# A change to a kernel

A Trainium2 kernel in raw Bass. Each change is traced through the code before it is run; then its result is given, and at the end why.

## The inputs

From the reference program:

~~~python
D_MODEL = 1024
BATCH = 1
SEQ = 512
DEPTH = 2
DEC_BATCH = 8
DEC_SEQ = 8
PAST_LEN = 2048
PAGE_SIZE = 128
HEAD_DIM = 64
A_HEADS = 8
A_KV_HEADS = 2
IDX_HEADS = 8
IDX_DIM = 64
TOPK_MAX = 256
B_HEADS = 8
C_HEADS = 8
C_KV_HEADS = 4
D_FF = 4 * D_MODEL
ROPE_THETA = 10000.0
NORM_EPS = 1e-6
SUBLN_EPS = 1e-5
Q_BLOCK = 128
A_Q_W = A_HEADS * HEAD_DIM
A_KV_W = A_KV_HEADS * HEAD_DIM
IDX_Q_W = IDX_HEADS * IDX_DIM
B_W = B_HEADS * HEAD_DIM
AB_SECTIONS = (A_Q_W, A_KV_W, A_KV_W, IDX_Q_W, IDX_DIM, IDX_HEADS, B_W, B_W, B_W)
AB_IN_W = A_Q_W + 2 * A_KV_W + IDX_Q_W + IDX_DIM + IDX_HEADS + 3 * B_W
AB_OUT_W = A_Q_W + B_W
C_Q_W = C_HEADS * 2 * HEAD_DIM
C_KV_W = C_KV_HEADS * 2 * HEAD_DIM
C_IN_W = C_Q_W + 2 * C_KV_W
kernel_name = 'hybrid_dsa_stickbreak_diffattn_step'
~~~

The reference program's inputs, by name, type and shape:

~~~text
x_prompt: float32 [1, 512, 1024]
x_sample: float32 [8, 8, 1024]
cache_a_k: float32 [1, 160, 128, 2, 64]
cache_a_v: float32 [1, 160, 128, 2, 64]
cache_a_kidx: float32 [1, 160, 128, 64]
cache_b_k: float32 [1, 160, 128, 8, 64]
cache_b_v: float32 [1, 160, 128, 8, 64]
cache_c_k: float32 [1, 160, 128, 4, 128]
cache_c_v: float32 [1, 160, 128, 4, 128]
page_table: int32 [8, 16]
norm_mix_pre: float32 [2, 1024]
norm_mix_post: float32 [2, 1024]
norm_ffn_pre: float32 [2, 1024]
norm_ffn_post: float32 [2, 1024]
w_in_ab: float32 [1, 1024, 2888]
w_out_ab: float32 [1, 1024, 1024]
w_in_c: float32 [1, 1024, 2048]
w_out_c: float32 [1, 1024, 1024]
c_lambda_q1: float32 [1, 64]
c_lambda_k1: float32 [1, 64]
c_lambda_q2: float32 [1, 64]
c_lambda_k2: float32 [1, 64]
c_subln: float32 [1, 128]
w_up: float32 [2, 1024, 4096]
w_down: float32 [2, 4096, 1024]
~~~

## The kernel

This version passes the check below. Parts that the changes do not touch are left out, as marked.

~~~python
import math
from contextlib import ExitStack
import concourse.bass as bass
import numpy as np
from concourse import mybir
F32 = mybir.dt.float32
I32 = mybir.dt.int32
ALU = mybir.AluOpType
ACT = mybir.ActivationFunctionType
AX = mybir.AxisListType
ds = bass.ds
P = 128
# ... lines 13 to 63 left out
CONST = [("ones", 128), ("ident", 128), ("rot", 128), ("zeros", 128), ("cos", T), ("sin", T),
# ... lines 65 to 69 left out
CW = 0
# ... lines 71 to 73 left out
def constants():
# ... lines 75 to 77 left out
    put("ident", np.eye(P))
# ... lines 79 to 114 left out
def trunk(nc, x_t, weights, w_v_ab, gains, subln, lambdas, const, pages, kidx, kv_ab, kv_c,
          y_t, ak_t, ik_t, bk_t, v_ab, ck_t, v_c):
    with ExitStack() as ctx:
        def sb(name, width, dt=F32):
            return ctx.enter_context(nc.sbuf_tensor(name, [P, width], dt))
        def sem(name):
            return ctx.enter_context(nc.semaphore(name))
        n_phys = kidx.shape[0]
        cst = sb("cst", CW)
        C = {n: cst[:, COFF[n]:COFF[n] + w] for n, w in CONST}
# ... lines 125 to 188 left out
        ps_all = ctx.enter_context(nc.psum_tensor("ps", [P, 4096], F32))
        ps = [ps_all[:, i * 1024:(i + 1) * 1024] for i in range(4)]
        banks = ps_all[:].rearrange("p (b x) -> p b x", b=8)[:, :, 0:TH]
# ... lines 192 to 227 left out
        PH = {"I": {n: sem(f"pI_{n}") for n in ("qk", "read", "soft")}}
        for kind in ("AB", "C"):
            PH[kind] = {n: sem(f"p{kind}_{n}") for n in
                        ("qk", "read", "max", "exp", "soft", "turned", "turn_out", "pv", "out")}
        SM = {}
        for kind in ("ab", "c"):
            SM[kind] = {n: sem(f"s{kind}_{n}") for n in
                        ("staged", "cleared", "queries", "pen_all", "qk", "out_a", "out_b", "max", "prob", "sp1", "sp2", "sp3", "prob_b", "turned",
# ... lines 236 to 381 left out
        def _(sp):
            n0 = COFF["rot"]
            sp.dma_start(cst[:, 0:n0], const[:, 0:n0]).then_inc(loads0, 16)
# ... lines 385 to 389 left out
            sp.dma_start(cst[:, n0:CW], const[:, n0:CW]).then_inc(loads, 16)
# ... lines 391 to 411 left out
        def _(pool):
# ... lines 413 to 458 left out
        def _(pe):
# ... lines 460 to 662 left out
                    rows = slice(64 * s, 64 * s + 64)
                    pe.matmul(ps[k % 2][:, s * 512:s * 512 + w], qk[rows, IQ + chunk, i * P:(i + 1) * P],
                              qk[rows, IK, 0:w], start=True, stop=True).then_inc(PH["I"]["qk"], 1)
            def i_sample(p):
                if p == 0:
                    pe.wait_ge(i_staged, 1)
                else:
                    pe.wait_ge(i_relu, 2 * p)
                pe.wait_ge(kidx_landed[p], 16 * (PAGES if p < 2 else 2 * PAGES))
                if p < 2:
                    pe.wait_ge(kidx_landed_pool[p], 16 * PAGES)
                for h in range(2):
                    for s in range(2):
                        for r in range(2):
                            rows, out = slice(64 * r, 64 * r + 64), slice(64 * (r ^ s), 64 * (r ^ s) + 64)
                            pe.matmul(ps[2 + s][out, h * 512:(h + 1) * 512], qz8[s][rows, p, 64 * r:64 * r + 64],
                                      kx[s][rows, p * 1024 + h * 512:p * 1024 + (h + 1) * 512], start=True, stop=True).then_inc(i_qk, 1)
            def i_new(k):
                pe.wait_ge(PH["I"]["read"], k - 1)
                for b in range(NB):
                    mm = pe.matmul(ps[k % 2][:, b * NS:(b + 1) * NS], qz8[b % 2][:, b // 2], qk[:, IK, SEQ:T], start=True, stop=True)
                mm.then_inc(PH["I"]["qk"], 2)
            pe.wait_ge(loads0, 32)
            first_stats()
            rotate_i = rotate(O_AB, 0, qk)
            def after_i(j, jstat, static):
                if j == 1:
                    pe.wait_ge(loads, 48)
                rotate_i(j, jstat, static)
                if j == 2:
                    pe.wait_ge(iw_b, 1)
                    for t in range(4):
                        pe.transpose(ps[3][:, t * 8:(t + 1) * 8], iw_t[:, t * P:(t + 1) * P], C["ident"][0:8, 0:8])
                    pe.matmul(ps[3][:, 512:512 + NS], C["expand"][0:8, :], iw_t[:, SEQ:T], start=True, stop=True).then_inc(iw_a, 1)
            dense(G_AB, O_AB, N_I, hs, peel=N_I, after=after_i, h0=0)
            rotate_i(N_I, N_I, True)
            pe.wait_ge(dense_out, N_I)
            pe.wait_ge(rope_done, 2)
            for what in ORDER_I:
                if what == "N":
                    i_new(AT_NEW)
                elif what[0] == "P":
                    i_prompt(int(what[1:]))
                else:
                    i_sample(int(what[1:]))
            pe.wait_ge(i_relu, NB)
            pe.wait_ge(PH["I"]["read"], AT_NEW + 1)
            for slot in range(2):
                pe.sem_inc(kv_free[slot], 4)
            parts = [(ps[2], 0, 0, 512), (ps[2], 512, 512, 512), (ps[3], 0, HALF, NS)]
            for n, (t, lo, at, w) in enumerate(parts):
                for s in range(2):
                    for p in range(NB // 2):
                        mm = pe.matmul(t[32 * p:32 * p + 32, lo:lo + w], wz[:, 2 * p + s], relu8[2 * p + s][:, at:at + w],
                                       start=(s == 0), stop=(s == 1))
                        if n == 2 and s == 1:
                            mm.then_inc(i_add, 1)
            pe.wait_ge(PH["I"]["read"], len(UNITS_I) + 1)
            def rotate_a(j, jstat, static):
                c = j - ROT_A
                if c > AK - AQ:
                    return
                if j == AT_V:
                    pe.wait_ge(pen_ready, 1)
                    token_major(0, wv, 640, 16)
                if j == AT_V + 1:
                    pe.wait_ge(vtok_out, 5)
                    for slot in range(2, KVR):
                        pe.sem_inc(kv_free[slot], 4)
                if c < 0:
                    return
                pe.wait_ge(dense_out, N_I + c + 1)
                if c >= 2:
                    pe.wait_ge(rope_read, c - 1)
                for h in range(2):
                    mm = pe.matmul(ps[2 + c % 2][:, h * 512:h * 512 + TH], C["rot"], qk[:, AQ + c, h * TH:(h + 1) * TH],
                                   start=True, stop=True)
                mm.then_inc(rot_done, 1)
            dense(G_AB + N_I, O_AB + N_I, N_AB - N_I, hs, peel=N_AB - N_I, after=rotate_a)
            pe.wait_ge(rope_read, 5)
# ... lines 743 to 748 stand in the diff
                    pe.wait_ge(ph["read"], t)
                for s in range(2):
                    rows = slice(64 * s, 64 * s + 64)
                    mm = pe.matmul(ps[0][:, s * 512:s * 512 + w], qk[rows, qc_, i * P:(i + 1) * P], qk[rows, kc_, 0:w],
                                   start=True, stop=(t < UNITS_A))
                    if t < UNITS_A:
                        mm.then_inc(ph["qk"], 1)
                if t >= UNITS_A:
                    for s in range(2):
                        pe.matmul(ps[0][:, s * 512 + i * P:s * 512 + w], C["ident"], C["strict"],
                                  start=False, stop=True).then_inc(ph["qk"], 1)
            def q_turn(t, r):
                qc_, kc_, vc_, oc_, i, u, w = unit_ab(t)
                if r >= len(heads_turned(t)):
                    return
                if r == 0:
                    pe.wait_ge(ph["soft"], t + 1)
                if t:
                    pe.wait_ge(ph["turn_out"], rounds_to(t) + r)
                elif r:
                    pe.wait_ge(ph["turn_out"], r)
                for n, s in enumerate(heads_turned(t)[r]):
                    for j in range(i + 1):
                        out = ps[1][:, n * w + j * P:n * w + (j + 1) * P]
                        if t < UNITS_A:
                            mm = pe.matmul(out, sp_ab[:, u, s * 512 + j * P:s * 512 + (j + 1) * P], dg_a[u][:, s * P:(s + 1) * P],
                                           start=True, stop=True)
                        else:
                            mm = pe.transpose(out, qk[:, AQ + 2 * u + s, j * P:(j + 1) * P], C["ident"])
                mm.then_inc(ph["turned"], 1)
# ... lines 779 to 784 stand in the diff
                    for s in range(2):
                        mm = pe.matmul(ps[1][64 * s:64 * s + 64, 512:640], vt[:, j, vc_ + 64 * s:vc_ + 64 * s + 64],
                                       tp_ab[:, u, s * 512 + j * P:s * 512 + (j + 1) * P], start=(j == 0), stop=(j == i))
                        if j == i:
                            mm.then_inc(ph["pv"], 1)
            def key_group(p, g, e):
                if g == 4:
                    return qk[:, AK, SEQ:T], [qk[:, BK + c, SEQ:T] for c in range(4)]
                slot = 2 * (g % 2) + e
                pe.wait_ge(kv_landed[slot], uses_k0(p) * 64 + 64 * (g // 2 + 1))
                keys = kv_ring[:, slot].rearrange("p (n x) -> p n x", n=GP)
# ... lines 796 to 809 stand in the diff
                    ka, kb = key_group(p, g, e)
                    for o in range(2):
                        r = 64 * e + 32 * o
                        pe.matmul(ps[2][r:r + 32, 0:w], qz_a[:, e, 32 * o:32 * o + 32], ka, start=False, stop=True).then_inc(sm["qk"], 1)
            def keys_b(p, g):
                w = 512 if g < 4 else NS
                if p * 5 + g:
                    pe.wait_ge(sm["out_b"], p * 5 + g)
                for e in range(2):
                    ka, kb = key_group(p, g, e)
                    for c in ((2, 3, 0, 1), (0, 1, 2, 3))[e]:
                        mm = pe.matmul(ps[2][32 * c:32 * c + 32, 512:512 + w], qz_b[:, e, 32 * c:32 * c + 32], kb[c],
                                       start=(e == 0), stop=(e == 1))
                        if g < 4:
                            mm.then_inc(kv_free[2 * (g % 2) + e], 1)
                        elif e == 1:
                            mm.then_inc(sm["new_b"], 1)
            def turn(p, g, src, prob, out, count):
                if g == 0:
                    pe.wait_ge(prob, p + 1)
                if count:
                    pe.wait_ge(out, count)
                for j in range(4 * g, min(4 * g + 4, 17)):
                    mm = pe.transpose(ps[3][:, (j % 4) * P:(j % 4 + 1) * P], src[:, j * P:(j + 1) * P], C["ident"])
                mm.then_inc(sm["turned"], 1)
            def turn_a(p, g):
                turn(p, g, s_a, sm["prob"], sm["turn_b"], p * 5 + g)
            def turn_b(p, g):
                turn(p, g, z_b, sm["prob_b"], sm["turn_a"], p * 5 + g + 1)
            def values(p, g):
                if g == 0:
                    if p:
                        pe.wait_ge(sm["done"], p)
                    pe.matmul(ps[3][:, 512:832], C["zeros"], cst[:, 0:320], start=True, stop=False)
                pe.wait_ge(sm["turn_a"], p * 5 + g + 1)
                pe.wait_ge(sm["turn_b"], p * 5 + g + 1)
                for e in range(2):
                    slot = 2 * (g % 2) + e
                    if g < 4:
                        pe.wait_ge(kv_landed[slot], uses_v0(p) * 64 + 64 * (g // 2 + 1))
                    for pp in range(4 if g < 4 else 1):
                        t = 4 * g + pp
                        row = kv_ring[:, slot, pp * 640:(pp + 1) * 640] if g < 4 else vt[:, 4, 0:640]
                        for o in range(2):
                            r = 64 * e + 32 * o
                            pe.matmul(ps[3][r:r + 32, 512:576], pt_a[:, t * P + r:t * P + r + 32], row[:, 64 * o:64 * o + 64],
                                      start=False, stop=False)
                        for c in ((2, 3, 0, 1), (0, 1, 2, 3))[e]:
                            mm = pe.matmul(ps[3][32 * c:32 * c + 32, 576 + P * e:576 + P * (e + 1)], pt_b[:, t * P + 32 * c:t * P + 32 * c + 32],
                                           row[:, P * (c + 1):P * (c + 2)], start=False, stop=(t == 16 and e == 1))
                            if g < 4 and pp == 3:
                                mm.then_inc(kv_free[slot], 1)
                            if g == 4 and e == 1:
                                mm.then_inc(sm["pv"], 1)
            def pick(p):
                pe.wait_ge(sm["weighed"], p + 1)
                pe.matmul(ps[3][:, 512:576], om[:, 0:P], C["sel_a"], start=True, stop=True)
                for e in range(2):
                    mm = pe.matmul(ps[3][:, 576:640], om[:, P * (e + 1):P * (e + 2)], C["sel_b"], start=(e == 0), stop=(e == 1))
                mm.then_inc(sm["picked"], 1)
            for t in range(STEPS_AB):
                p, q = t // 8, t % 8
                if t < UNITS_AB:
                    q_scores(t)
                if 2 <= t < UNITS_AB + 2:
                    q_turn(t - 2, 0)
                if q == 1 and p >= 2:
                    pick(p - 2)
                if q < 5 and p:
                    turn_a(p - 1, q)
                if q < 5 and p < 4:
                    keys_a(p, q)
                if 2 <= t < UNITS_AB + 2:
                    q_turn(t - 2, 1)
                if q < 5 and p:
                    turn_b(p - 1, q)
                if q < 5 and p < 4:
                    keys_b(p, q)
                if p:
                    for g in ({4: (0,), 5: (1,), 6: (2,), 7: (3, 4)} if p < 4 else {2: (0,), 3: (1,), 4: (2,), 5: (3, 4)}).get(q, ()):
# ... lines 890 to 900 left out
                        pe.wait_ge(merged, layer * MERGES + 5 * j + 3)
                        norm_stats(2 * layer + 1)
                down(layer)
            block_tail(0, G_OUT0, O_OUT0, G_UP0, O_UP0)
            def c_product(i, which):
                g = G_C + 2 + 2 * i
                first, second = wring[:, g % RING], wring[:, (g + 1) % RING]
                w, y = {P1: (first[:, 0:4], quad(hs, 0, 0)), P2: (first[:, 4:8], quad(hs, 1, 0)), P5: (scc[:, 0], tcc[:, 0]),
                        P6: (scc[:, 1], tcc[:, 1]), P7: (second[:, 0:4], tcc[:, 2]), P4: (second[:, 4:8], tcc[:, 3]),
                        P3: (scc[:, 2], quad(hs, 1, 1))}[which]
                if which in (P5, P6, P7, P3):
                    pe.wait_ge(cw_sums, 4 * i + {P5: 1, P6: 2, P7: 3, P3: 4}[which])
                if i == 0 and which in (P5, P6, P4):
                    pe.wait_ge(ch_sums, {P5: 1, P6: 3, P4: 4}[which])
                for k in range(4):
                    mm = pe.matmul(banks[:, which], w[:, k], y[:, k], start=(k == 0), stop=(k == 3))
                    if k == 0 and which == P3:
                        mm.then_inc(w_used, 2)
                mm.then_inc(c_prod, 1)
            def c_rotate(j, which):
                if (j, which) not in ROPE_NO:
                    return
                r = ROPE_NO[j, which]
                if r >= 4:
                    pe.wait_ge(c_merged, 5 * (r // 4))
                if r:
                    pe.wait_ge(c_read, r)
                pe.matmul(banks[:, 7], C["rot"], thalf(qc[:, r // 2], r % 2), start=True, stop=True).then_inc(c_rot, 1)
            def c_pair(j):
                g = G_C + 2 + 2 * j
                for n in range(2):
                    pe.wait_ge(w_landed[(g + n) % RING], 16 * ((g + n) // RING + 1))
                pe.wait_ge(dense_out, O_C + 1) if j == 0 else pe.wait_ge(c_kept, j)
                c_product(j, P1)
                c_rotate(j, P1)
                pe.wait_ge(dense_out, O_C + 2) if j == 0 else pe.wait_ge(c_merged, 5 * j - 1)
                c_product(j, P2)
                c_rotate(j, P2)
                c_product(j, P5)
                c_rotate(j, P5)
                c_product(j, P6)
                if j == 1:
                    pe.wait_ge(c_merged, 5)
                    norm_stats(2, tokens=True)
                    pe.wait_ge(rstd_ready, 3)
                c_product(j, P7)
                c_rotate(j, P7)
                if j:
                    pe.wait_ge(c_merged, 5 * j)
                c_product(j, P4)
                c_rotate(j, P4)
                c_product(j, P3)
            def turn_values(t, b0):
                m = P if t < 4 else NS
                for b in range(b0, b0 + 2):
                    mm = pe.transpose(ps_all[0:m, 512 * V_BANK[t] + P * b:512 * V_BANK[t] + P * (b + 1)],
                                      v_raw[:, b, t * P:t * P + m], C["ident"])
                if b0:
                    mm.then_inc(vtok_ready, 1)
            opening(1, G_C, O_C)
            for j in range(C_PAIRS):
                c_pair(j)
            pe.wait_ge(c_merged, 5 * C_PAIRS - 1)
            for t in range(3):
                turn_values(t, 0)
            pe.wait_ge(c_read, ROPES)
            turn_values(3, 0)
            pe.wait_ge(c_merged, 5 * C_PAIRS)
            turn_values(4, 0)
            for t in range(5):
                turn_values(t, 2)
            pe.wait_ge(c_roped, ROPES)
            cph, sm = PH["C"], SM["c"]
            def p_scores(n):
                body, chunk, i, u, w = unit_c(n)
                if n:
                    pe.wait_ge(cph["exp"], n)
                for s in range(2):
                    rows = slice(64 * s, 64 * s + 64)
                    pe.matmul(ps[0][:, s * 512:s * 512 + w], qc[rows, chunk, i * P:(i + 1) * P], qc[rows, 8 + body, 0:w],
# ... lines 981 to 989 stand in the diff
            def p_sums(n):
                body, chunk, i, u, w = unit_c(n)
                pe.wait_ge(cph["turn_out"], n + 1)
                if n:
                    pe.wait_ge(cph["out"], n)
                for j in range(i + 1):
                    mm = pe.matmul(ps[1][:, 512:640], vtc[:, j, body * P:(body + 1) * P], tp_c[:, u, j * P:(j + 1) * P],
                                   start=(j == 0), stop=(j == i))
                mm.then_inc(cph["pv"], 1)
            def c_keys(b, g):
                n = b * 5 + g
                w = 512 if g < 4 else NS
                lo = (n % 2) * 512
                if g == 0:
                    pe.wait_ge(sm["staged"], b + 1)
                if n >= 2:
                    pe.wait_ge(sm["out_a"], n - 1)
                if g < 4:
                    pe.wait_ge(kv_landed[g], uses_k(b) * 64 + 64)
                    slot = kv_ring[:, g, 0:GP * 512].rearrange("p (n x) -> p n x", n=GP)
                    kc = [slot[:, :, P * c:P * (c + 1)] for c in range(4)]
                else:
                    kc = [qc[:, 8 + c, SEQ:T] for c in range(4)]
                for c in range(4):
                    pe.matmul(ps[2][32 * c:32 * c + 32, lo:lo + w], qz_c[:, b % 2, 32 * c:32 * c + 32], kc[c],
                              start=True, stop=True).then_inc(kv_free[g] if g < 4 else sm["qk"], 1)
            def c_turn(b, n):
                if n == 0:
                    pe.wait_ge(sm["prob"], b + 1)
                if b * 5 + n >= 1:
                    pe.wait_ge(sm["turn_a"], b * 5 + n)
                for j in range(4 * n, min(4 * n + 4, 17)):
                    mm = pe.transpose(ps[3][:, (j % 4) * P:(j % 4 + 1) * P], s_c[:, b % 2, j * P:(j + 1) * P], C["ident"])
                mm.then_inc(sm["turned"], 1)
            def c_values(b, g):
                e = b % 2
                if g == 0 and b:
                    pe.wait_ge(sm["done"], b)
                pe.wait_ge(sm["turn_a"], b * 5 + g + 1)
                if g < 4:
                    pe.wait_ge(kv_landed[g], uses_v(b) * 64 + 64)
                for pp in range(4 if g < 4 else 1):
                    t = 4 * g + pp
                    row = kv_ring[:, g, pp * 512:(pp + 1) * 512] if g < 4 else vtc[:, 4, :]
                    for c in range(4):
                        mm = pe.matmul(ps[3][32 * c:32 * c + 32, 512:640], pt_c[:, e, t * P + 32 * c:t * P + 32 * c + 32],
                                       row[:, P * c:P * (c + 1)], start=(t == 0), stop=(t == 16))
                        if g < 4 and pp == 3:
                            mm.then_inc(kv_free[g], 1)
                        if g == 4:
                            mm.then_inc(sm["pv"], 1)
            def c_pick(b):
                pe.wait_ge(sm["weighed"], b + 1)
                pe.matmul(ps[3][:, 512:576], om_c[:, b % 2], C["sel_c"], start=True, stop=True).then_inc(sm["picked"], 1)
            def sub_prompt(j):
                pe.wait_ge(sub_sq, 2 * j + 2)
                pe.wait_ge(cph["exp"], UNITS_C) if j == 0 else pe.wait_ge(sub_rstd, j)
                for e in range(2):
                    mm = pe.matmul(ps[0][:, e * 512:(e + 1) * 512], C["ones"], sub_b[j % 3][:, e * 512:(e + 1) * 512], start=True, stop=True)
                mm.then_inc(sub_stat, 1)
            for n in range(STEPS_C):
                b, quarter = n // 4, n % 4
                if 2 <= n < UNITS_C + 2:
                    p_turn(n - 2)
                if n < UNITS_C:
                    p_scores(n)
                if n == 0:
                    pe.wait_ge(vtok_out, 10)
                if quarter == 0 and b < NB:
                    c_keys(b, 0)
                    c_keys(b, 1)
                if quarter == 0 and b:
                    c_turn(b - 1, 0)
                if quarter == 1 and b >= 2:
                    c_pick(b - 2)
                if quarter == 1 and b:
                    c_turn(b - 1, 1)
                if quarter == 1 and b < NB:
                    for g in range(2, 5):
                        c_keys(b, g)
                if quarter == 1 and b:
                    c_turn(b - 1, 2)
                if quarter == 2 and b:
                    c_turn(b - 1, 3)
                    c_values(b - 1, 0)
                    c_values(b - 1, 1)
                if quarter == 3 and b:
                    c_turn(b - 1, 4)
                    c_values(b - 1, 2)
                    c_values(b - 1, 3)
                    c_values(b - 1, 4)
                if 2 <= n < UNITS_C + 2:
                    p_sums(n - 2)
# ... lines 1083 to 1088 stand in the diff
            block_tail(1, G_OUT1, O_OUT1, G_UP1, O_UP1)
            half_stats(3, 1)
        @block.scalar
        def _(act):
            def rstd_of(ni, tokens=False):
                act.wait_ge(stat_done, ni)
                if tokens:
                    act.activation(small[:, 24:28], ps[3][:, 900:904], ACT.Ln, bias=eps, scale=1.0 / D)
                    act.activation(small[0:NS, 28:29], ps[3][0:NS, 904:905], ACT.Ln, bias=eps[0:NS], scale=1.0 / D)
                act.activation(two(rstd[:, 0:T]), halves(ps[3]), ACT.Ln, bias=eps, scale=1.0 / D)
                act.drain()
                if tokens:
                    act.activation(small[:, 24:28], small[:, 24:28], ACT.Exp, scale=-0.5)
                    act.activation(small[0:NS, 28:29], small[0:NS, 28:29], ACT.Exp, scale=-0.5)
                act.activation(rstd[:, 0:T], rstd[:, 0:T], ACT.Exp, scale=-0.5).then_inc(rstd_ready, 1)
            def first_norm():
                for k in range(KD):
                    if k % 2 == 0:
                        act.wait_ge(x_landed[k // 2], 16)
                    if k >= 2:
                        act.wait_ge(sq0_used, k - 1)
                    act.activation(sqs[:, k % 2], xs[:, k], ACT.Square).then_inc(sq0_ready, 1)
                act.wait_ge(sq0_used, KD)
                act.activation(two(rstd[:, 0:T]), halves(ps[3]), ACT.Ln, bias=eps, scale=1.0 / D)
                act.drain()
                act.activation(rstd[:, 0:T], rstd[:, 0:T], ACT.Exp, scale=-0.5).then_inc(rstd_ready, 1)
            def factor(c, h):
                act.wait_ge(stat_half, 2 * c + h + 1)
                act.activation(thalf(rstd, h), ps[3][:, h * 512:h * 512 + TH], ACT.Ln, bias=eps, scale=1.0 / D)
                act.drain()
                act.activation(thalf(rstd, h), thalf(rstd, h), ACT.Exp, scale=-0.5).then_inc(rstd_half, 1)
            def gained(c, h, k0, k1):
                for k in range(k0, k1):
                    act.wait_ge(x_ready, 2 * KD * c + KD * h + k + 1)
                    g = KD * (2 * c + 2) + k
                    act.activation(thalf(hs[:, k], h), thalf(xs[:, k], h), ACT.Copy, scale=gain[:, g:g + 1]).then_inc(h_ready, 1)
            def squared(h):
                for k in range(KD):
                    act.activation(thalf(fb[:, k], h), thalf(xs[:, k], h), ACT.Square).then_inc(sqx_ready, 1)
            def closing(c, g0, sub=1):
                first = KD - SPLIT[c]
                for j in range(first):
                    act.wait_ge(w_used, g0 + (j + 1) * sub)
                    if j >= 2:
                        act.wait_ge(sq_used, SQ_BASE[c] + j - 1)
                    act.activation(two(sqs[:, j % 2]), halves(ps[j % 2]), ACT.Square).then_inc(sq_ready, 1)
                    g = KD * (2 * c + 1) + j
                    act.activation(two(fb[:, j]), halves(ps[j % 2]), ACT.Copy, scale=gain[:, g:g + 1]).then_inc(dense_out, 1)
                def part(j, h):
                    if h == 0:
                        act.wait_ge(half_done, HALF_BASE[c] + OPENED[c] + j - first + 1)
                        act.wait_ge(sq_used, SQ_BASE[c] + j - 1)
                    else:
                        act.wait_ge(w_used, g0 + (j + 1) * sub)
                    z = ps[j % 2][:, h * 512:h * 512 + TH]
                    act.activation(thalf(sqs[:, j % 2], h), z, ACT.Square).then_inc(sq_ready, 1)
                    g = KD * (2 * c + 1) + j
                    op = act.activation(thalf(fb[:, j], h), z, ACT.Copy, scale=gain[:, g:g + 1])
                    if h == 1:
                        op.then_inc(dense_out, 1)
                for j in range(first, KD):
                    part(j, 0)
                for j in range(first, KD - 1):
                    part(j, 1)
                factor(c, 0)
                early = 4 if SPLIT[c] == 2 else KD
                if c < 3:
                    gained(c, 0, 0, early)
                    if SPLIT[c] == 1:
                        squared(0)
                part(KD - 1, 1)
                if c < 3:
                    gained(c, 0, early, KD)
                factor(c, 1)
                if c < 3:
                    if SPLIT[c] == 2:
                        squared(0)
                    gained(c, 1, 0, KD)
                    squared(1)
            def up_outputs(layer, g0, o0):
                for j in range(2):
                    act.wait_ge(w_used, g0 + j + 1)
# ... lines 1171 to 1224 left out
            def i_prompt(k):
# ... lines 1226 to 1230 left out
                if k >= 2:
                    act.wait_ge(PH["I"]["soft"], k - 1)
# ... lines 1233 to 1269 left out
            def stage_queries():
                act.wait_ge(rope_done, 10)
                act.wait_ge(SM["ab"]["cleared"], 1)
                for e in range(2):
# ... lines 1274 to 1279 left out
                    for h in range(2):
                        col = e * 16 + h * 8
                        act.activation(sel_e[:, h, e].rearrange("p (x q) -> p x q", q=8),
                                       C["ident"][:, col:col + 8].unsqueeze(1).broadcast_to([P, 8, 8]), ACT.Copy)
                act.drain()
                act.sem_inc(SM["ab"]["queries"], 1)
            for j in range(N_I, N_AB):
# ... lines 1287 to 1290 left out
                if 0 <= c <= AK - AQ:
                    act.wait_ge(rot_done, N_I + c + 1)
                    if c == 0:
                        act.wait_ge(PH["I"]["soft"], len(UNITS_I))
# ... lines 1295 to 1311 left out
            def q_exp(t):
                *_, i, u, w = unit_ab(t)
# ... lines 1314 to 1318 left out
            def q_abs(t):
                *_, i, u, w = unit_ab(t)
# ... lines 1321 to 1324 left out
            def q_log(t):
                *_, i, u, w = unit_ab(t)
# ... lines 1327 to 1331 left out
            def q_soft(t):
                *_, i, u, w = unit_ab(t)
                act.wait_ge(logs_done, t - UNITS_A + 1)
                z = qk[:, AQ + 2 * u:AQ + 2 * u + 2, 0:w]
                act.activation(z, z, ACT.Exp).then_inc(ph["soft"], 1)
            def q_turn_out(t, r):
                *_, i, u, w = unit_ab(t)
# ... lines 1339 to 1434 left out
            for t in (1, 3):
                act.wait_ge(vtok_ready, 5 + t + 1)
                act.activation(vtc[:, t, :], ps_all[:, 512 * V_BANK[t]:512 * V_BANK[t] + 512], ACT.Copy,
# ... lines 1438 to 1443 left out
            cph, sm = PH["C"], SM["c"]
            def p_exp(n):
                body, chunk, i, u, w = unit_c(n)
                act.wait_ge(cph["max"], n + 1)
                if n >= 2:
                    act.wait_ge(cph["turned"], n - 1)
# ... lines 1450 to 1452 left out
                op.then_inc(cph["exp"], 1)
            def p_turn_out(n):
                body, chunk, i, u, w = unit_c(n)
                act.wait_ge(cph["turned"], n + 1)
                if n >= 2:
                    act.wait_ge(cph["pv"], n - 1)
                act.activation(tp_c[:, u, 0:w], ps[1][:, 0:w], ACT.Copy).then_inc(cph["turn_out"], 1)
# ... lines 1460 to 1468 left out
            def sub_square(c):
                act.wait_ge(cph["out"], 4 * c + 4)
# ... lines 1471 to 1514 left out
        def _(dve):
# ... lines 1516 to 1705 left out
            def i_prompt(k):
# ... lines 1707 to 1715 left out
                op.then_inc(PH["I"]["soft"], 1)
# ... lines 1717 to 1830 left out
            with dve.Fori(0, 5):
                for _ in range(3):
# ... lines 1833 to 1878 left out
            def q_max(t):
                *_, i, u, w = unit_ab(t)
# ... lines 1881 to 1888 left out
            def q_mix(t):
                *_, i, u, w = unit_ab(t)
# ... lines 1891 to 1893 left out
                for s in range(2):
                    op = dve.tensor_scalar(dg_a[u][:, s * P:(s + 1) * P], C["ident"], st_p[:, u, 4 + s:5 + s], None, ALU.mult)
                op.then_inc(ph["soft"], 1)
            def q_copy(t):
                *_, i, u, w = unit_ab(t)
# ... lines 1899 to 1902 left out
            def q_break(t):
                *_, i, u, w = unit_ab(t)
# ... lines 1905 to 1918 left out
            def stage(p):
                for e in range(2):
# ... lines 1921 to 1926 left out
                    for h in range(2):
                        col = p * 32 + (e * 16 + h * 8)
                        dve.tensor_copy(sel_e[:, h, e].rearrange("p (x q) -> p x q", q=8),
                                        C["ident"][:, col:col + 8].unsqueeze(1).broadcast_to([P, 8, 8]))
# ... lines 1931 to 2103 left out
            for t in (0, 2, 4):
                m = P if t < 4 else NS
                dve.wait_ge(vtok_ready, 5 + t + 1)
                dve.tensor_scalar(vtc[0:m, t, :], ps_all[0:m, 512 * V_BANK[t]:512 * V_BANK[t] + 512], small[0:m, 24 + t:25 + t], None,
# ... lines 2108 to 2113 left out
            cph, sm = PH["C"], SM["c"]
            def p_max(n):
                body, chunk, i, u, w = unit_c(n)
                both = ps[0][:].rearrange("p (s x) -> p s x", s=2)
                dve.wait_ge(cph["qk"], 2 * n + 2)
# ... lines 2119 to 2121 left out
                dve.tensor_reduce(st_c[:, u, 0:2], both[:, :, 0:w], AX.X, ALU.max, negate=True).then_inc(cph["max"], 1)
            def p_mix(n):
                body, chunk, i, u, w = unit_c(n)
                dve.wait_ge(cph["exp"], n + 1)
# ... lines 2126 to 2128 left out
                dve.tensor_scalar(dg_c[:, u], C["ident"], st_c[:, u, 4:5], None, ALU.mult)
                dve.drain()
                z0, z1 = (sp_c[:, u, s * 512:s * 512 + w] for s in range(2))
                dve.scalar_tensor_tensor(z0, z1, st_c[:, u, 6:7], z0, ALU.mult, ALU.add).then_inc(cph["soft"], 1)
            def p_out(n):
                body, chunk, i, u, w = unit_c(n)
                dve.wait_ge(cph["pv"], n + 1)
                dve.tensor_copy(hs[:, chunk, i * P:(i + 1) * P], ps[1][:, 512:640]).then_inc(cph["out"], 1)
# ... lines 2137 to 2282 left out
~~~

## The check

Each version is built for the chip and then run in the instruction-level simulator with its race detector on. The run must end, and the outputs must be finite and agree with the reference within bounds. A version can fail by a data race, a semaphore race, a deadlock, NaN or inf, wrong values, a read of memory that it has not written, or a refusal by the build. The simulator fills memory that was never written with NaN and refuses most reads of bytes that still belong to an earlier tile.

## Change 1, to the kernel above

~~~diff
--- before.py
+++ after.py
@@ -743,6 +743,9 @@
             pe.wait_ge(dense_out, N_AB)
             pe.wait_ge(rope_done, 10)
             ph, sm = PH["AB"], SM["ab"]
+            def keep_busy(bank, n):
+                for _ in range(n):
+                    pe.matmul(ps_all[:, 512 * bank:512 * bank + 384], C["ident"], cst[:, 0:384], start=True, stop=True)
             def q_scores(t):
                 qc_, kc_, vc_, oc_, i, u, w = unit_ab(t)
                 if t:
@@ -779,6 +782,8 @@
             def q_sums(t):
                 qc_, kc_, vc_, oc_, i, u, w = unit_ab(t)
                 pe.wait_ge(ph["turn_out"], rounds_to(t + 1))
+                if t == 4:
+                    keep_busy(2, 9)
                 if t:
                     pe.wait_ge(ph["out"], t)
                 for j in range(i + 1):
@@ -796,14 +801,17 @@
                 return keys[:, :, 0:P], [keys[:, :, P * (c + 1):P * (c + 2)] for c in range(4)]
             def keys_a(p, g):
                 w = 512 if g < 4 else NS
+                if p == 0 and g == 0:
+                    pe.wait_ge(sm["queries"], 1)
+                    keep_busy(4, 10)
                 if g == 0:
                     pe.wait_ge(sm["staged"], p + 1)
-                if p == 0 and g == 0:
-                    pe.wait_ge(sm["queries"], 1)
                 if p == 0 and g == 1:
                     pe.wait_ge(sm["pen_all"], 1)
                 if p * 5 + g:
                     pe.wait_ge(sm["out_a"], p * 5 + g)
+                if p == 0 and g == 2:
+                    keep_busy(4, 5)
                 pen = pen_s[:, (g % 2) * 512:(g % 2 + 1) * 512] if g < 4 else pen_s[:, HALF:IW]
                 pe.matmul(ps[2][:, 0:w], sel_e[:, min(g // 2, 1)].rearrange("p e x -> p (e x)"), pen, start=True, stop=False)
                 for e in range(2):
@@ -981,9 +989,11 @@
                               start=True, stop=True).then_inc(cph["qk"], 1)
             def p_turn(n):
                 body, chunk, i, u, w = unit_c(n)
-                pe.wait_ge(cph["soft"], n + 1)
                 if n:
                     pe.wait_ge(cph["turn_out"], n)
+                if n in (1, 2):
+                    keep_busy(2, 5)
+                pe.wait_ge(cph["soft"], n + 1)
                 for j in range(i + 1):
                     mm = pe.matmul(ps[1][:, j * P:(j + 1) * P], sp_c[:, u, j * P:(j + 1) * P], dg_c[:, u], start=True, stop=True)
                 mm.then_inc(cph["turned"], 1)
@@ -1083,6 +1093,7 @@
                 if n >= UNITS_C:
                     sub_prompt(n - UNITS_C)
             c_pick(NB - 1)
+            keep_busy(2, 6)
             pe.wait_ge(sub_sq, KD + 1)
             pe.matmul(ps[1][:, 0:512], C["ones"], sub_b[1][:, 0:512], start=True, stop=True).then_inc(sub_stat, 1)
             pe.wait_ge(sub_done, 5)
~~~

### Trace

1. Hunks in order.
 - Hunk 1 adds `keep_busy(bank, n)`: n matmuls into `ps_all[:, 512*bank:512*bank+384]`, reading `C["ident"]` and `cst[:, 0:384]`, with no increments.
 - Hunk 2: `q_sums(4)` gains nine matmuls on bank 2, between the `turn_out` and `out` waits.
 - Hunk 3: `keys_a(0,0)` waits `queries`, runs ten on bank 4, then waits `staged`; `keys_a(0,2)` runs five on bank 4 after `out_a`.
 - Hunk 4: `p_turn` waits `turn_out` before `soft`, with five on bank 2 for n of 1 and 2.
 - Hunk 5: six on bank 2 after the last `c_pick`.

2. Hunk 1, legality. The output is 384 fp32, 1536 bytes at the start of a 2 KiB bank, so one bank; the Trainium skill allows 512 columns per matmul. `ps[i]` spans 1024 columns, so bank 2 is `ps[1][:, 0:512]` and bank 4 is `ps[2][:, 0:512]`. `CONST` begins ones, ident, rot, so `cst[:, 0:384]` is those three. The load splits at `COFF["rot"]` = 256. Is rot in place? PE passed `pe.wait_ge(loads, 48)` in `after_i` and already multiplies by `C["rot"]` in `rotate_a`. `c_rotate` still uses rot in layer 1, so the bytes stay good. The name is defined in the same PE body, ahead of its callers.

3. Hunk 3, first call. Who last used bank 4? `rotate_a` writes `ps[2 + c % 2]`, c = 0, 2, 4 landing on `ps[2]`. It waits `rope_read, c - 1` before reuse: c = 2 needs 1, c = 4 needs 3, so the count is one per c. `pe.wait_ge(rope_read, 5)` after the dense therefore covers c = 4. The earlier index sums in `ps[2]` precede these on PE and are closed by the `pen_ready` wait. `q_scores(0)` uses `ps[0]`. Could `staged` have been the only guard on a bank 4 reader? The last printed user is c = 4's product, and that wait covers it.

4. Could swapping `staged` and `queries` lock up? Both are waits on one queue with only matmuls between, and none of those signals anything. Both must be satisfied before the pen matmul either way, and no increment moved. `sel_e` is still read after both.

5. Hunk 3, g = 2. `p * 5 + g` = 2, so `out_a >= 2` has passed: g = 0 and g = 1 scores have left `ps[2][:, 0:512]`. The original overwrites all 512 columns on 128 partitions at exactly this point, so the filler touches less. The following pen matmul has `start=True`, which clears the bits for the whole bank and overwrites; the `start=False` key matmuls then add onto pen alone.

6. Hunk 2. Bank 2 is written by `q_turn` at `n * w + j * P`; the value sums go to columns 512:640, bank 3, so an open sum is untouched. The wait `rounds_to(5)` covers every turned round of units 0 to 4. Has `q_turn(5)` been issued already, so that its unread result is overwritten? That depends on where `q_sums` is called, among the lines left out. `q_turn(t - 2)` is printed at step t; layer 1's twin pair puts `p_turn(n - 2)` and `p_sums(n - 2)` in one step. If the call has the same lag, the bank holds nothing unread. The printed lines do not settle it, nor do they show a conflict. The next writer, `q_turn(5)`, is on PE, whose matmuls the Trainium skill says start and complete in program order.

7. Hunk 4. n = 1: `turn_out >= 1` means ACT's `activation(tp_c..., ps[1][:, 0:w])` for unit 0 is complete; filler follows, then `soft >= 2`, then real matmuls with `start=True`. n = 2 is the same with 2. Do `turn_values` banks overlap? `vtok_out >= 10` at step 0 precedes step 3, where `p_turn(1)` runs. n = 0 keeps only `soft`. Does ACT's turn-out for unit n - 1 need anything PE has yet to issue? It needs `turned >= n`, issued a step earlier, and `pv >= n - 2`, also earlier; no cycle. `sp_c` and `dg_c` are still read after `soft`.

8. Hunk 5. The last `p_sums` waited `turn_out >= UNITS_C`, so bank 2 has been read out. `sub_prompt` writes `ps[0]` and `c_pick` writes `ps[3]`. The filler sits before the `sub_sq` wait, then the sum of squares uses `start=True` over columns 0:512, so no residue remains.

9. Weighing: every filler lands on a bank whose reader has been waited for, and every next use starts afresh. The riskiest access is bank 2 in `q_sums(4)`, held by `pe.wait_ge(ph["turn_out"], rounds_to(t + 1))` so long as no later round has been issued. A pass is expected, with that unseen call position as the remaining doubt.

Verdict before the run: it passes the check (chance of passing: 90 in 100).

### Result

The version passed the check. It also gave the right result on a Trainium2 chip.

## Why change 1 passed

A near version failed with a data race:

~~~text
PsumBankConflict: PSUM bank conflict (core 0): DVE READ(ps) and the earlier PE WRITE(ps) both use PSUM bank 3, partitions 0-31, and nothing orders them: the earlier instruction is PE instruction #594 and engine DVE is only synchronized with PE instructions through #583.
Prior Instruction I-6100 :  PE Matmult out=[dt.float32@ps_set+1664:[[4096, 128], [1, 384]]] in=[dt.float32@cst_set:[[3152, 128], [1, 384]], dt.float32@cst_set+128:[[3152, 128], [1, 128]]] start_tensor_calc=True stop_tensor_calc=True tile_size=(128, 128) tile_position=(0, 0) 
[cut]
~~~

From that version to this one (the hunks that bear on the fault; 3 others are left out):

~~~diff
--- before.py
+++ after.py
@@ -744,11 +744,9 @@
             pe.wait_ge(rope_done, 10)
             ph, sm = PH["AB"], SM["ab"]
-            def keep_busy(n):
+            def keep_busy(bank, n):
                 for _ in range(n):
-                    pe.matmul(ps[1][:, 640:1024], C["ident"], cst[:, 0:384], start=True, stop=True)
+                    pe.matmul(ps_all[:, 512 * bank:512 * bank + 384], C["ident"], cst[:, 0:384], start=True, stop=True)
             def q_scores(t):
                 qc_, kc_, vc_, oc_, i, u, w = unit_ab(t)
-                if t in (4, 7):
-                    keep_busy(2)
                 if t:
                     pe.wait_ge(ph["read"], t)
@@ -784,9 +782,7 @@
             def q_sums(t):
                 qc_, kc_, vc_, oc_, i, u, w = unit_ab(t)
-                if t in (3, 4):
-                    keep_busy(3)
                 pe.wait_ge(ph["turn_out"], rounds_to(t + 1))
                 if t == 4:
-                    keep_busy(6)
+                    keep_busy(2, 9)
                 if t:
                     pe.wait_ge(ph["out"], t)
@@ -994,9 +990,9 @@
             def p_turn(n):
                 body, chunk, i, u, w = unit_c(n)
-                if n in (1, 2):
-                    keep_busy(5)
-                pe.wait_ge(cph["soft"], n + 1)
                 if n:
                     pe.wait_ge(cph["turn_out"], n)
+                if n in (1, 2):
+                    keep_busy(2, 5)
+                pe.wait_ge(cph["soft"], n + 1)
                 for j in range(i + 1):
                     mm = pe.matmul(ps[1][:, j * P:(j + 1) * P], sp_c[:, u, j * P:(j + 1) * P], dg_c[:, u], start=True, stop=True)
~~~

The filler writes PSUM, so it is safe only where the bank's last reader has been waited for. The Trainium skill's PSUM page states the rule: two different engines that access one bank and quadrant at the same time collide, even at disjoint columns.

The near version shows the break. It wrote `ps[1][:, 640:1024]`, column 1664 of `ps_all`, matching the message's `ps_set+1664`, hence bank 3. The value sums use that bank at columns 512:640. In layer 1 DVE copies them out, in `p_out`, from `ps[1][:, 512:640]`; layer 0's copy is among the lines left out. There the filler stood ahead of `pe.wait_ge(ph["out"], t)` in `q_sums`, and ahead of `p_sums`' `out` wait in `p_turn`. A third filler, in `q_scores`, had no `out` wait of its own. Nothing at the first two places ordered the filler with DVE's read of the latest sum. Which call is #594 the message does not say; a copy of a finished sum is the likely reader.

This version writes bank 2 there, whose contents are turned blocks. In `p_turn`, `pe.wait_ge(cph["turn_out"], n)` now comes first, so ACT's read of `ps[1][:, 0:w]` is complete. In `q_sums`, the line is `pe.wait_ge(ph["turn_out"], rounds_to(t + 1))`. DVE's copy from bank 3 can run meanwhile. The next PE use opens with `start=True`, so nothing is added onto a filler value.

The trace in hindsight. The forecast was right. Steps 6 and 7 decided it: they put the filler in bank 2, kept the sums at 512:640 in bank 3, and tied the bank to `turn_out`. 

Recounted: 384 fp32 is 1536 bytes; bank 4 is column 2048, the start of `ps[2]`; `p_turn(1)` runs at step 3; ACT's turn-out of unit n - 1 needs `pv` n - 2.

Step 6 rested on the left-out call of `q_sums`. The clean run settles its doubt that an unread `q_turn(5)` result was overwritten. Step 3 left out where `token_major` writes, though `vtok_out` was waited on before.

To carry over. When filler matmuls are added to keep TensorE busy, name the PSUM bank they write and check that a wait on that bank's last reader on another engine stands before them; unused columns of a bank give no protection.
